# A change to a kernel

A Trainium2 kernel in raw Bass. Each change is traced through the code before it is run; then its result is given, and at the end why.

## The inputs

From the reference program:

~~~python
D_MODEL = 1024
BATCH = 1
SEQ = 512
DEPTH = 2
GRID_W = 64
CTX_LEN = 256
HEAD_DIM = 64
RET_HEADS = 4
RET_W = RET_HEADS * HEAD_DIM
ATT_Q_HEADS = 8
ATT_KV_HEADS = 2
ATT_GROUP = ATT_Q_HEADS // ATT_KV_HEADS
ATT_W = ATT_Q_HEADS * HEAD_DIM
KV_W = ATT_KV_HEADS * HEAD_DIM
CM_GROUPS = 4
CM_CH = 64
CM_W = CM_GROUPS * CM_CH
MIX_W = RET_W + ATT_W + CM_W
IN_SPLITS = (RET_W, RET_W, RET_W, RET_W, ATT_W, KV_W, KV_W, CM_W, CM_W)
IN_W = 4 * RET_W + ATT_W + 2 * KV_W + 2 * CM_W
CHUNK = 128
WINDOW = 128
BLOCK = 128
FFN_HID = -(-8 * D_MODEL // (3 * 256)) * 256
ROPE_BASE = 10000.0
AX_PAIRS = HEAD_DIM // 4
EPS = 1e-6
kernel_name = 'hymba_style_retention_swa_gmlp_dit_trunk'
F32 = jnp.float32
_drawn_inputs = setup_inputs
def setup_inputs(seed: int = 0) -> dict:
    key = jax.random.key(seed)
    ks = jax.random.split(key, 22)
    nrm = lambda k, shape, s: jax.random.normal(k, shape, F32) * s
    base_logit = jnp.log(jnp.exp2(5.0 + jnp.arange(RET_HEADS, dtype=F32)) - 1.0)
    return {
        'x': nrm(ks[0], (BATCH, SEQ, D_MODEL), 1.0),
        'c': nrm(ks[1], (BATCH, D_MODEL), 1.0),
        'ctx': nrm(ks[2], (BATCH, CTX_LEN, D_MODEL), 1.0),
        'c_ctx': nrm(ks[3], (D_MODEL,), 1.0),
        'w_mod': nrm(ks[4], (DEPTH, D_MODEL, 6 * D_MODEL), 0.5 * D_MODEL ** -0.5),
        'b_mod': nrm(ks[5], (DEPTH, 6 * D_MODEL), 0.02),
        'norm1_g': 1.0 + nrm(ks[6], (DEPTH, D_MODEL), 0.02),
        'norm2_g': 1.0 + nrm(ks[7], (DEPTH, D_MODEL), 0.02),
        'w_in': nrm(ks[8], (DEPTH, D_MODEL, IN_W), D_MODEL ** -0.5),
        'ret_decay_f': base_logit + nrm(ks[9], (DEPTH, RET_HEADS), 0.1),
        'ret_decay_b': base_logit + nrm(ks[10], (DEPTH, RET_HEADS), 0.1),
        'ret_norm_g': 1.0 + nrm(ks[11], (DEPTH, RET_W), 0.02),
        'attn_sink': nrm(ks[12], (DEPTH, ATT_Q_HEADS), 0.5),
        'cm_norm_g': 1.0 + nrm(ks[13], (DEPTH, CM_W), 0.02),
        'cm_w_s': nrm(ks[14], (DEPTH, CM_GROUPS, CHUNK, CHUNK), CHUNK ** -0.5),
        'cm_b_s': 1.0 + nrm(ks[15], (DEPTH, CM_GROUPS, CHUNK), 0.1),
        'w_out': nrm(ks[16], (DEPTH, MIX_W, D_MODEL), MIX_W ** -0.5),
        'w_gate': nrm(ks[17], (DEPTH, D_MODEL, FFN_HID), D_MODEL ** -0.5),
        'w_up': nrm(ks[18], (DEPTH, D_MODEL, FFN_HID), D_MODEL ** -0.5),
        'w_down': nrm(ks[19], (DEPTH, FFN_HID, D_MODEL), FFN_HID ** -0.5),
        'final_norm_g': 1.0 + nrm(ks[20], (D_MODEL,), 0.02),
    }
def setup_inputs(seed=0):
    import zlib
    import numpy as np
    out = dict(_drawn_inputs(seed))
    spreads = {}
    factors = {'norm1_g': 6.922,
     'norm2_g': 6.584,
     'ret_norm_g': 8.0,
     'attn_sink': 8.0,
     'cm_norm_g': 8.0,
     'cm_b_s': 3.667,
     'final_norm_g': 2.953}
    for name, (base, spread) in spreads.items():
        noise = np.random.default_rng([zlib.crc32(name.encode()), seed]).standard_normal(out[name].shape)
        drawn = base * np.exp(spread * noise) if base else spread * noise
        out[name] = __import__('jax').numpy.asarray(drawn.astype(out[name].dtype))
    for name, factor in factors.items():
        out[name] = (out[name] * factor).astype(out[name].dtype)
    return out
~~~

## The kernel

This version passes the check below. Parts that the changes do not touch are left out, as marked.

~~~python
from contextlib import ExitStack
import concourse.bass as bass
from concourse import mybir
F32 = mybir.dt.float32
F32R = mybir.dt.float32r
ALU = mybir.AluOpType
ACT = mybir.ActivationFunctionType
AX_X = mybir.AxisListType.X
P = 128
D = 1024
KC = D // P
DEPTH = 2
SX = 512
SC = 256
NT = SX + SC
HD = 64
EPS = 1e-6
SCALE = HD ** -0.5
FFN = 2816
FSTEPS = FFN // 256
IN_W = 2304
MASKED = -1e30
C_RQ, C_RK, C_RV, C_RG, C_AQ, C_AK, C_CU, C_CV = 0, 256, 512, 768, 1024, 1536, 1792, 2048
PANELS = ["rv", "rk", "akav", "rq", "cv", "cu", "aq0", "aq1", "rg"]
# ... lines 25 to 30 stand in the diff
K_ALL = 3458
DIST_W = 896
class Chain:
    def __init__(self, eng, sem):
        self.eng, self.sem, self.n, self.shift = eng, sem, 0, 0
    def then(self, ins):
        ins.then_inc(self.sem, 1)
        self.n += 1
        return ins
    def wait(self):
        self.eng.wait_ge(self.sem, self.n + self.shift)
    def link(self, ins):
        self.then(ins)
        self.wait()
        return ins
def trunk(nc, x, c, ctx_in, c_ctx, w_mod, b_mod, norm1_g, norm2_g, w_in, ret_decay_f, ret_decay_b, ret_norm_g,
          attn_sink, cm_norm_g, cm_w_s, cm_b_s, w_out, w_gate, w_up, w_down, final_norm_g, consts, out):
    stack = ExitStack()
    with stack:
# ... lines 50 to 52 left out
        def sem(name):
            if name not in sems:
                sems[name] = stack.enter_context(nc.semaphore(name))
            return sems[name]
        def overlay(specs, under=()):
            with ExitStack() as phase:
                for name, shape, dt in list(under) + list(specs):
                    t = phase.enter_context(nc.sbuf_tensor(name, shape, dt))
                    made[name] = t
            return [made[s[0]] for s in specs if not s[0].startswith("n")]
        made = {}
        K = sb("consts_sb", [P, K_ALL])
        xT = sb("xT", [P, KC, NT])
        zh = sb("zh", [P, KC, NT], F32R)
        zl = sb("zl", [P, KC, NT], F32R)
        raw = [sb(f"raw{i}", [P, 2048]) for i in range(2)]
        wh = [sb(f"wh{i}", [P, 2, 1024], F32R) for i in range(2)]
        wl = [sb(f"wl{i}", [P, 2, 1024], F32R) for i in range(2)]
        wsT = sb("wsT", [P, DEPTH, 512])
        bsb = sb("bsb", [P, DEPTH, 2, P])
        vcol = sb("vcol", [P, N_ROWS + N_BROWS])
# ... lines 74 to 78 left out
        lg = sb("lg", [P, 16])
        nlg = sb("nlg", [P, 16])
# ... lines 81 to 85 left out
        blk = K[:, K_BLK:K_BLK + P]
        sel = K[0:4, K_SEL:K_SEL + 2]
        dist = K[:, K_DIST:K_DIST + DIST_W]
# ... lines 89 to 100 left out
        overlay(norm_bufs)
        norm_later = tuple(made[n] for n in ("nsq", "nacc", "nrb", "nxz"))
# ... lines 103 to 120 stand in the diff
            ("hh", [P, 2, 2, NT], F32R), ("hl", [P, 2, 2, NT], F32R), ("gs", [P, NT], F32), ("hf", [P, NT], F32),
            ("raw_d", [P, 2048], F32), ("raw_m", [P, 2048], F32), ("wh_d", [P, 2, 1024], F32R),
            ("wl_d", [P, 2, 1024], F32R), ("wh_m", [P, 2, 1024], F32R), ("wl_m", [P, 2, 1024], F32R)])
        fz, = overlay([("fz", [P, KC, SX], F32)], under=[(n + "_f", s, d) for n, s, d in norm_bufs])
        otok, = overlay([("otok", [P, 4, D], F32)],
                        under=[(n + "_g", s, d) for n, s, d in norm_bufs] + [("fz_g", [P, KC, SX], F32)])
        ps = stack.enter_context(nc.psum_tensor("ps", [P, 8, 512], F32))
        def parts(l_or_w):
            return [(0, SX, 0)] + ([(SX, NT, 1)] if l_or_w else [])
# ... lines 130 to 135 left out
        A_IN = [0, NP_IN + 4 + FSTEPS]
        A_OUT = [a + NP_IN for a in A_IN]
        A_GATE = [a + 4 for a in A_OUT]
        N_MODB = 2 * NP_IN
        B_UP = [N_MODB, N_MODB + FSTEPS]
        J_IN, J_FFN = 4, 4 + NP_IN
# ... lines 142 to 148 left out
        def _(sp):
            def startup_panel(q):
                dst = [raw[0], raw[1], raw_s][q % 3]
# ... lines 152 to 161 left out
            rows = 0
            for v, n in ((norm1_g.rearrange("l (k p) -> (l k) p", p=P), 16), (norm2_g.rearrange("l (k p) -> (l k) p", p=P), 16),
                         (final_norm_g.rearrange("(k p) -> k p", p=P), 8), (ret_norm_g.rearrange("l (k p) -> (l k) p", p=P), 4),
                         (cm_norm_g.rearrange("l (k p) -> (l k) p", p=P), 4)):
                sp.dma_start(rows_a[rows:rows + n, :], v).then_inc(sem("ld_small"), 16)
# ... lines 167 to 209 left out
            def load_out(l, p):
                a_free(A_OUT[l] + p)
                dst = raw[0][:, :].rearrange("p (k n) -> p k n", k=KC)
                cols = slice(256 * p, 256 * p + 256)
                sp.dma_start(dst[:, 0:2, :], wout_v[l][:, 0:2, cols]).then_inc(sem(f"ld_out{l}"), 16)
                for part in range(2):
                    rows = w_out[l, 256 + 256 * part:512 + 256 * part, cols].rearrange("(k p) n -> p k n", p=HD)
# ... lines 217 to 248 left out
            for l in range(DEPTH):
# ... lines 250 to 255 left out
                sp.wait_ge(sem("use_a"), 2 * A_GATE[l])
# ... lines 257 to 270 left out
                             otok[:, t, 512 * half:512 * half + 512]).then_inc(sem("stored"), 16)
            sp.wait_ge(sem("stored"), 16 * 8)
        @block.gpsimd
        def _(pool):
            def lo(dst, src, hi, done):
                nc.gpsimd.tensor_tensor(dst, src, hi.bitcast(F32), ALU.subtract).then_inc(sem(done), 1)
            def raw_half(buf, h):
                return buf[:, :].rearrange("p (k j n) -> p j k n", k=KC, j=2)[:, h]
# ... lines 279 to 305 left out
            for l in range(DEPTH):
                if l:
                    norm(2, NT)
# ... lines 309 to 314 stand in the diff
                lo_b(B_UP[l], 0)
                lo_b(B_UP[l], 1)
# ... lines 317 to 337 left out
        def _(act):
            ch = Chain(act, sem("act_chain"))
            def copy(dst, src):
                return nc.scalar.activation(dst, src, ACT.Copy)
# ... lines 342 to 345 left out
            def hi_a(a, h, loaded, value, first=False):
# ... lines 347 to 349 left out
                else:
                    act.wait_ge(sem("use_a"), 2 * a + h - 1)
                copy(slot_half(wh[0], h), raw_half(raw[0], h)).then_inc(sem("hiA"), 1)
            def hi_modb(b, h, first=False):
# ... lines 354 to 356 left out
                else:
                    act.wait_ge(sem("use_b"), 2 * b + h - 1)
                copy(wh[1][:, h, :], raw[1][:, 1024 * h:1024 * h + 1024]).then_inc(sem("hiB"), 1)
            def hi_b(l, s, h):
                act.wait_ge(sem(f"ld_up{l}"), 16 * (s + 1))
                act.wait_ge(sem("use_b"), 2 * (B_UP[l] + s) + h - 1)
# ... lines 363 to 419 left out
            for l in range(DEPTH):
# ... lines 421 to 434 left out
                for p, name in enumerate(PANELS):
                    for h in range(2):
                        n = 2 * p + h
                        act.wait_ge(sem("use_a"), 2 * (a0 + p) + h + 1)
# ... lines 439 to 445 left out
                        if is_rope:
                            dst = {"rk": rk[:, h], "rq": rq[:, h], "akav": ak, "aq0": aq[:, h], "aq1": aq[:, 2 + h]}[name]
                            if ctx:
                                copy(dst[:, SX:NT], pc)
                            if rope_n >= 2:
                                act.wait_ge(sem(f"rope_done{l}"), rope_n - 1)
                            copy(rtmp[:, rope_n % 2, :], px).then_inc(sem(f"ev_in{l}"), 1)
                            rope_n += 1
                        else:
                            func = {"cv": ACT.Gelu_apprx_tanh, "cu": ACT.Gelu_apprx_tanh, "rg": ACT.Silu}.get(name, ACT.Copy)
                            dst = {"rv": vT[:, h], "akav": vT[:, 2], "cv": vT[:, h], "cu": cu[:, h], "rg": rg[:, h]}[name]
                            if name == "cv" and h == 0:
                                act.wait_ge(sem(f"vtr_mm{l}"), 3)
                            if ctx:
                                nc.scalar.activation(dst[:, SX:NT], pc, func)
                            nc.scalar.activation(dst[:, 0:SX], px, func).then_inc(sem(f"ev_in{l}"), 1)
                        if l == 0 and h == 0:
                            hi_modb(2 * p + 1, 0)
                            hi_modb(2 * p + 1, 1)
# ... lines 465 to 492 stand in the diff
                    nc.scalar.activation(TC[:, b, :], dist[:, 0:640], ACT.Exp, bias=blg[:, i:i + 1], scale=lg[:, i:i + 1])
                    if h:
# ... lines 495 to 513 stand in the diff
                def softmax(u):
                    i, kv = units[u]
                    wd = len(local(i)) * P + SC
# ... lines 517 to 525 left out
                def after(u):
                    nonlocal g
                    i, kv = units[u]
                    for kk in range(len(local(i)) + 2):
# ... lines 530 to 532 left out
                        copy(pT[:, kk, :], ps[:, 5 + g % 2, :]).then_inc(sem(f"at_pt{l}"), 1)
                        g += 1
                    if kv == 1:
                        act.wait_ge(sem(f"at_o{l}"), u + 1)
# ... lines 537 to 544 stand in the diff
                        a = A_OUT[l] + p + 1
                        if p < 3:
# ... lines 547 to 561 left out
                def chunk(s, h, par):
                    n = 2 * s + h
                    act.wait_ge(sem("use_b"), 2 * (B_UP[l] + s) + h + 1)
                    act.wait_ge(sem(f"ev_h{l}"), n + 1)
                    nc.scalar.activation(gs[:, 0:SX], ps[:, 3 * h, :], ACT.Silu).then_inc(sem(f"gs_rdy{l}"), 1)
                    if l == 0:
                        nc.scalar.activation(gs[:, SX:NT], ps[:, 3 * h + 2, 0:SC], ACT.Silu).then_inc(sem(f"gs_rdy{l}"), 1)
                    return n
                def chunk_hi(s, h, par):
                    n = 2 * s + h
                    act.wait_ge(sem(f"ev_h{l}"), n + 2)
                    copy(hh[:, par, h, 0:W], hf[:, 0:W]).then_inc(sem(f"hh_rdy{l}"), 1)
# ... lines 574 to 608 left out
        def _(dve):
# ... lines 610 to 616 left out
                dve.wait_ge(sem("mod_fin"), J + 1)
                b = vcol[:, bass.ds(N_ROWS + 4 * J, 4)].unsqueeze(2).to_broadcast([P, 4, 2])
                V.tensor_tensor(modcol[:, bass.ds(4 * J, 4), :],
                                ps[:, MODCOLS[0], 256:264].rearrange("p (i s) -> p i s", i=4), b, ALU.add).then_inc(sem("modcol_rdy"), 1)
# ... lines 621 to 629 left out
            def add_square(u, k, W):
                nsq, nacc = (norm_later if u else norm_start)[0:2]
                dve.wait_ge(sem("nsq_rdy"), 8 * u + k + 1)
                if k:
                    dve.wait_ge(sem("nacc_rdy"), 8 * u + k)
                    ins = V.tensor_tensor(nacc[:, 0:W], nacc[:, 0:W], nsq[:, k % 2, 0:W], ALU.add)
# ... lines 636 to 701 left out
            def norm(u, W):
# ... lines 703 to 706 left out
                if u < 4:
                    dve.wait_ge(sem("modcol_rdy"), (J_IN, J_FFN, 24, 24)[u])
# ... lines 709 to 716 left out
                if u == 4:
                    for k in range(KC):
                        V.scalar_tensor_tensor(fz[:, k, :], xT[:, k, 0:SX], vcol[:, R_NF + k:R_NF + k + 1], nrb[:, 0:SX],
                                               ALU.mult, ALU.mult).then_inc(sem("fz_rdy"), 1)
                    return
                sh = 48 * l + KC * (3 if second else 0)
                def lo(k):
                    if k in Z_DVE:
                        dve.wait_ge(sem("nzf_rdy"), 8 * u + k + 1)
                        dve.wait_ge(sem("zh_rdy"), 8 * u + k + 1)
                        V.tensor_tensor(zl[:, k, 0:W], nxz[:, k % 3, 0:W], zh[:, k, 0:W].bitcast(F32), ALU.subtract
                                        ).then_inc(sem("z_dve"), 1)
# ... lines 729 to 745 left out
            for l in range(DEPTH):
                W = NT if l == 0 else SX
                norm(2 * l, NT)
                def lo_modb(b):
                    for h in range(2):
# ... lines 751 to 756 stand in the diff
                for p, name in enumerate(PANELS):
                    for h in range(2):
                        if name in ("rk", "rq", "aq0", "aq1") or (name == "akav" and h == 0):
                            dst = {"rk": rk[:, h], "rq": rq[:, h], "akav": ak, "aq0": aq[:, h], "aq1": aq[:, 2 + h]}[name]
                            dve.wait_ge(sem(f"ev_in{l}"), 2 * p + h + 1)
# ... lines 762 to 765 left out
                            V.tensor_tensor(dst[:, 0:SX], dst[:, 0:SX], shuf[:, :], ALU.add).then_inc(sem(f"rope_done{l}"), 1)
                            rope_n += 1
                            dve.wait_ge(sem(f"rope_done{l}"), rope_n)
                        if l == 0 and 2 * p + h + 1 < N_MODB:
# ... lines 770 to 796 stand in the diff
                    for r in range(2):
                        src = ps[:, 5 + r, :] if s == 0 else ps[:, 7, SC * r:SC * r + SC]
                        dst = cmf[:, e % 2, 0:n]
                        g = vcol[:, R_CN + 2 * l + r:R_CN + 2 * l + r + 1]
                        bias = bsb[:, l, r, :].unsqueeze(1).to_broadcast([P, n // P, P])
                        ch.link(V.scalar_tensor_tensor(dst.rearrange("p (t q) -> p t q", q=P),
                                                       src.rearrange("p (t q) -> p t q", q=P), g, bias, ALU.mult, ALU.add))
                        V.tensor_tensor(dst, dst, cu[:, r, c0:c1], ALU.mult).then_inc(sem(f"cm_f{l}"), 1)
                        dve.wait_ge(sem(f"cm_hi{l}"), e + 1)
                        V.tensor_tensor(zl[:, 6 + r, c0:c1], dst, zh[:, 6 + r, c0:c1].bitcast(F32), ALU.subtract
# ... lines 807 to 817 stand in the diff
                    ch.link(V.tensor_tensor(T[:, b, 384:512], T[:, b, 384:512], eye, ALU.add))
# ... lines 819 to 825 stand in the diff
                    if h < 3:
                        table(h + 1)
                    for c, s in jobs:
                        n = (SX, SC)[s]
                        if s == 0 and c >= 4:
                            tab = TC[:, h % 2, P - P * (c - 4):P - P * (c - 4) + SX]
                        else:
                            off = 384 - P * (c - 4 * s)
                            tab = T[:, h % 2, off:off + n]
                        dve.wait_ge(sem(f"ret_sc{l}"), j + 1)
                        if j >= 3:
                            dve.wait_ge(sem(f"ret_pv{l}"), j - 2)
# ... lines 838 to 862 stand in the diff
                    return list(range(max(i - 1, 0), min(i + 1, 3) + 1)) if i < 4 else []
                def scores(u):
                    i, kv = units[u]
                    nl = P * len(local(i))
# ... lines 867 to 870 left out
                    for c in range(4):
                        hd = 4 * kv + c
                        dve.wait_ge(sem(f"at_sc{l}"), 4 * u + c + 1)
# ... lines 874 to 879 left out
                    V.tensor_tensor(stats[:, u % 2, 8:12], sinkb[:, 8 * l + 4 * kv:8 * l + 4 * kv + 4], stats[:, u % 2, 4:8],
                                    ALU.add).then_inc(sem(f"at_nb{l}"), 1)
                def weights(u):
                    i, kv = units[u]
# ... lines 884 to 891 left out
                def rest(u):
                    i, kv = units[u]
                    if kv:
                        dve.wait_ge(sem(f"at_hi{l}"), u // 2 + 1)
                        q = slice(P * i, P * i + P)
                        V.tensor_tensor(zl[:, 2:6, q], ps[:, 7, :].rearrange("p (c q) -> p c q", c=4),
# ... lines 898 to 906 stand in the diff
                        n = 2 * p + h
                        dve.wait_ge(sem("use_a"), 2 * (A_OUT[l] + p) + h + 1)
                        for c0, c1, s in parts(l == 0):
                            last = V.scalar_tensor_tensor(xT[:, n, c0:c1], ps[:, h + 2 * s, 0:c1 - c0],
# ... lines 911 to 974 left out
        def _(pe):
            MM, TR = nc.tensor.matmul, nc.tensor.transpose
# ... lines 977 to 988 left out
                last.then_inc(sem("mod_fin"), 1)
# ... lines 990 to 998 left out
            for k in range(KC):
                if k >= 2:
                    pe.wait_ge(sem("xt_evac"), k - 1)
                for t in range(6):
                    dst = ps[:, k % 2, P * t:P * t + P] if t < 4 else ps[:, 2 + k % 2, P * (t - 4):P * (t - 4) + P]
# ... lines 1004 to 1024 left out
            def three_pass(wt_h, wt_l, h, dsts, ctx, norm_u=None):
                for k in range(KC):
# ... lines 1027 to 1029 left out
                    for c0, c1, s in parts(ctx):
                        dst = dsts[s]
# ... lines 1032 to 1035 left out
            def panel_half(a, h, ctx, norm_u=None):
                pe.wait_ge(sem("loA"), 2 * a + h + 1)
                three_pass(wh[0], wl[0], h, (ps[:, h, :], ps[:, h + 2, 0:SC]), ctx, norm_u).then_inc(sem("use_a"), 1)
            for l in range(DEPTH):
# ... lines 1040 to 1042 left out
                def in_step(p, ctx, first=False):
                    for h in range(2):
                        if not first:
                            pe.wait_ge(sem(f"ev_in{l}"), 2 * p + h - 1)
                        panel_half(A_IN[l] + p, h, ctx, 2 * l if first and h == 0 else None)
                        if l == 0:
                            if h == 0 and not first:
                                mod_finish(J_IN + p - 1)
                            b = 2 * p + h
                            for hh_ in range(2):
                                pe.wait_ge(sem("lo_modb"), 2 * b + hh_ + 1)
                                last = mod_half(2 * h + hh_, wh[1][:, hh_, :], wl[1][:, hh_, :])
                                last.then_inc(sem("use_b"), 1)
# ... lines 1056 to 1067 stand in the diff
                    last.then_inc(sem(f"vtr_mm{l}"), 1)
# ... lines 1069 to 1080 stand in the diff
                        for t in range((4, 2)[s]):
                            for g2 in range(2):
                                cols = (0, SC * r)[s] + P * t
                                last = MM(ps[64 * g2:64 * g2 + 64, (5 + r, 7)[s], cols:cols + P],
                                          cvt[:, 4 * s + t, P * r + HD * g2:P * r + HD * g2 + HD],
                                          wsT[:, l, P * (2 * r + g2):P * (2 * r + g2) + P], start=True, stop=True)
                last.then_inc(sem("cm_mm"), 1)
# ... lines 1088 to 1094 stand in the diff
                    q = slice(0, SX) if s == 0 else slice(SX, NT)
                    if j >= 3:
# ... lines 1097 to 1099 left out
                def value(j):
                    h, c, s = jobs[j]
                    b = 64 * (h % 2)
                    n = (SX, SC)[s]
# ... lines 1104 to 1109 stand in the diff
                    last.then_inc(sem(f"ret_pv{l}"), 1)
                for j in range(len(jobs)):
                    score(j)
                    if j >= 2:
# ... lines 1114 to 1147 stand in the diff
                    i, kv = units[u]
                    chunks = local(i) + [4, 5]
# ... lines 1150 to 1160 left out
                    for kk, tile in enumerate(chunks):
                        pe.wait_ge(sem(f"at_pt{l}"), g0 + kk + 1)
                        last = MM(ps[64 * kv:64 * kv + 64, 7, :], vtok[:, tile, 256 + HD * kv:256 + HD * kv + HD], pT[:, kk, :],
                                  start=(kk == 0), stop=(kk == len(chunks) - 1))
# ... lines 1165 to 1174 stand in the diff
                            pe.wait_ge(sem(f"ev_out{l}"), 2 * p + h - 1)
                        panel_half(A_OUT[l] + p, h, l == 0)
# ... lines 1177 to 1186 left out
                def down(s, par):
# ... lines 1188 to 1190 left out
                    for n in range(KC):
                        w = slice(P * n, P * n + P)
                        for c0, c1, sc in parts(l == 0):
# ... lines 1194 to 1197 left out
                            dst = ps[:, (0, 6)[n % 2], :] if sc == 0 else ps[:, (2, 7)[n % 2], 0:SC]
# ... lines 1199 to 1203 left out
                def ffn_step(s, par, first=False):
# ... lines 1205 to 1209 left out
                    for h in range(2):
                        pe.wait_ge(sem("loA"), 2 * a + h + 1)
# ... lines 1212 to 1214 left out
                        last.then_inc(sem("use_a"), 1)
# ... lines 1216 to 1219 left out
                            pe.wait_ge(sem("modcol_rdy"), J_FFN + s)
                        last = three_pass(wh[1], wl[1], h, (ps[:, 3 * h + 1, :], ps[:, 3 * h + 2, SC:2 * SC]), l == 0)
                        last.then_inc(sem("use_b"), 1)
# ... lines 1223 to 1290 left out
~~~

## The check

Each version is built for the chip and then run in the instruction-level simulator with its race detector on. The run must end, and the outputs must be finite and agree with the reference within bounds. A version can fail by a data race, a semaphore race, a deadlock, NaN or inf, wrong values, a read of memory that it has not written, or a refusal by the build. The simulator fills memory that was never written with NaN and refuses most reads of bytes that still belong to an earlier tile.

## Change 1, to the kernel above

~~~diff
--- before.py
+++ after.py
@@ -25,6 +25,7 @@
 PANEL_COL = {"rv": C_RV, "rk": C_RK, "akav": C_AK, "rq": C_RQ, "cv": C_CV, "cu": C_CU, "rg": C_RG}
 NP_IN = len(PANELS)
 NP_CTX = 3
+V_AT, CV_AT = 3, 6
 R_N1, R_N2, R_NF, R_RN, R_CN, N_ROWS = 0, 16, 32, 40, 44, 48
 N_BROWS = DEPTH * 48
 K_EYE, K_ONES, K_BLK, K_SEL, K_MASK, K_MASK3, K_DIST, K_RC, K_RS = 0, 128, 256, 384, 386, 1026, 1538, 2434, 2946
@@ -103,18 +104,22 @@
         Z_DVE = (0, 4)
         Z_POOL = tuple(k for k in range(KC) if k not in Z_DVE)
         attn_base = [("aq", [P, 4, NT], F32), ("ak", [P, NT], F32), ("vtok", [P, 6, 384], F32)]
-        mix_base = attn_base + [("rq", [P, 2, NT], F32), ("rk", [P, 2, NT], F32), ("rg", [P, 2, NT], F32),
-                                ("cu", [P, 2, NT], F32)]
+        attn_base += [("rg", [P, 2, NT], F32)]
+        mix_base = attn_base + [("rq", [P, 2, NT], F32), ("rk", [P, 2, NT], F32), ("cu", [P, 2, NT], F32)]
         mixers = mix_base + [("cvt", [P, 6, 256], F32), ("vT", [P, 3, NT], F32), ("rtmp", [P, 2, SX], F32),
                              ("shuf", [P, SX], F32), ("cmst", [P, 2, 24], F32)]
-        aq, ak, vtok, rq, rk, rg, cu, cvt, vT, rtmp, shuf, cmst = overlay(mixers)
+        aq, ak, vtok, rg, rq, rk, cu, cvt, vT, rtmp, shuf, cmst = overlay(mixers)
         cmf = rtmp
         cmsq = vT[:, 0:2, :].rearrange("p a (t n) -> p (a t) n", n=256)
         T, TC, TD, Pm, osb = overlay([
             ("T", [P, 2, DIST_W], F32), ("TC", [P, 2, 640], F32), ("TD", [P, 640], F32), ("Pm", [P, 3, SX], F32),
             ("osb", [P, 2, NT], F32)],
             under=[(n + "_r", s, d) for n, s, d in mix_base])
-        oc, gsq = T[:, 0, 0:NT], T[:, 1, 0:NT]
+        gn = Pm[:, :, :].rearrange("p a n -> p (a n)").rearrange("p (a n) -> p a n", a=2)
+        oc, gsq = gn[:, 0, :], gn[:, 1, :]
+        aqh, aql = zh[:, 2:6, :], zl[:, 2:6, :]
+        akh, akl = (t[1][:, :, :].rearrange("p h n -> p (h n)")[:, 0:2 * NT].rearrange("p (g n) -> p g n", g=2)
+                    for t in (wh, wl))
         s_at, pT = overlay([("s_at", [P, 2, 4, 640], F32), ("pT", [P, 5, SX], F32)],
                            under=[(n + "_a", s, d) for n, s, d in attn_base])
         hh, hl, gs, hf, raw_d, raw_m, wh_d, wl_d, wh_m, wl_m = overlay([
@@ -309,6 +314,17 @@
                     with pool.Fori(A_IN[l] + 1, A_OUT[l] + 1) as a:
                         lo_a(a, 0)
                         lo_a(a, 1)
+                for kv in range(2):
+                    pool.wait_ge(sem(f"qk_hi{l}"), kv + 1)
+                    rows, rest = slice(HD * kv, HD * kv + HD), slice(HD - HD * kv, P - HD * kv)
+                    zeros = blk[rest, HD * kv:HD * kv + HD].unsqueeze(1).to_broadcast([HD, NT // HD, HD])
+                    for t in (akh, akl):
+                        nc.gpsimd.tensor_tensor(t[rest, kv, :].rearrange("p (a n) -> p a n", n=HD), zeros, zeros, ALU.subtract)
+                    lo(akl[rows, kv, :], ak[rows, :], akh[rows, kv, :], f"qk_lo{l}")
+                for q in range(4):
+                    W = NT if l == 0 else SX
+                    pool.wait_ge(sem(f"qk_hi{l}"), 3 + q)
+                    lo(aql[:, q, 0:W], aq[:, q, 0:W], aqh[:, q, 0:W], f"qk_lo{l}")
                 with pool.Fori(A_OUT[l] + 1, A_GATE[l] + 1) as a:
                     lo_a(a, 0)
                     lo_a(a, 1)
@@ -465,28 +481,24 @@
                         if l == 0 and h == 1 and p + 1 < NP_IN:
                             hi_modb(2 * p + 2, 0)
                             hi_modb(2 * p + 2, 1)
-                    if p == NP_CTX - 1:
+                        if p == NP_IN - 1 and h == 0:
+                            act.wait_ge(sem("cm_var"), l + 1)
+                            nc.scalar.activation(cmst[:, 1, 0:4 * (W // P)], cmst[:, 1, 0:4 * (W // P)], ACT.Sqrt
+                                                 ).then_inc(sem("cm_std"), 1)
+                    if p == V_AT:
                         for v in range(3):
                             act.wait_ge(sem(f"vtr_mm{l}"), v + 1)
                             cols = slice(P * v, P * v + P)
                             copy(vtok[:, 4:6, cols], ps[:, 7, 0:SC].rearrange("p (t n) -> p t n", t=2))
                             copy(vtok[:, 0:4, cols], ps[:, 5 + v % 2, :].rearrange("p (t n) -> p t n", t=4)).then_inc(sem(f"vtr_ev{l}"), 1)
-                for v in range(2):
-                    act.wait_ge(sem(f"vtr_mm{l}"), 4 + v)
-                    cols = slice(P * v, P * v + P)
-                    if l == 0:
-                        copy(cvt[:, 4:6, cols], ps[:, 7, 0:SC].rearrange("p (t n) -> p t n", t=2))
-                    copy(cvt[:, 0:4, cols], ps[:, 5 + v % 2, :].rearrange("p (t n) -> p t n", t=4)).then_inc(sem(f"vtr_ev{l}"), 1)
-                nt = W // P
-                act.wait_ge(sem("cm_var"), l + 1)
-                nc.scalar.activation(cmst[:, 1, 0:4 * nt], cmst[:, 1, 0:4 * nt], ACT.Sqrt).then_inc(sem("cm_std"), 1)
-                e = 0
-                for c0, c1, s in parts(l == 0):
-                    for r in range(2):
-                        act.wait_ge(sem(f"cm_f{l}"), e + 1)
-                        copy(zh[:, 6 + r, c0:c1], cmf[:, e % 2, 0:c1 - c0]).then_inc(sem(f"cm_hi{l}"), 1)
-                        e += 1
-                for h in range(4):
+                    if p == CV_AT:
+                        for v in range(2):
+                            act.wait_ge(sem(f"vtr_mm{l}"), 4 + v)
+                            cols = slice(P * v, P * v + P)
+                            if l == 0:
+                                copy(cvt[:, 4:6, cols], ps[:, 7, 0:SC].rearrange("p (t n) -> p t n", t=2))
+                            copy(cvt[:, 0:4, cols], ps[:, 5 + v % 2, :].rearrange("p (t n) -> p t n", t=4)).then_inc(sem(f"vtr_ev{l}"), 1)
+                def tables(h):
                     act.wait_ge(sem(f"T_arg{l}"), h + 1)
                     i, b = l * 4 + h, h % 2
                     nc.scalar.activation(T[:, b, :], T[:, b, :], ACT.Exp)
@@ -495,19 +507,44 @@
                         act.wait_ge(sem(f"T_done{l}"), h)
                     nc.scalar.activation(TD[:, :], dist[:, 0:640], ACT.Exp, bias=blg[:, 8 + i:9 + i],
                                          scale=nlg[:, 8 + i:9 + i]).then_inc(sem(f"T_exp{l}"), 1)
+                tables(0)
+                e = 0
+                for c0, c1, s in parts(l == 0):
+                    for r in range(2):
+                        act.wait_ge(sem(f"cm_f{l}"), e + 1)
+                        copy(zh[:, 6 + r, c0:c1], cmf[:, e % 2, 0:c1 - c0]).then_inc(sem(f"cm_hi{l}"), 1)
+                        e += 1
+                for h in range(4):
+                    if h:
+                        tables(h)
+                    else:
+                        act.wait_ge(sem("use_a"), 2 * A_OUT[l])
+                        act.wait_ge(sem("use_b"), 2 * B_UP[l])
+                        act.wait_ge(sem(f"rope_done{l}"), 9)
+                        for kv in range(2):
+                            rows = slice(HD * kv, HD * kv + HD)
+                            copy(akh[rows, kv, :], ak[rows, :]).then_inc(sem(f"qk_hi{l}"), 1)
+                        for q in range(4):
+                            copy(aqh[:, q, 0:W], aq[:, q, 0:W]).then_inc(sem(f"qk_hi{l}"), 1)
                     if h % 2:
                         r = h // 2
                         act.wait_ge(sem(f"ret_pv{l}"), (r + 1) * (16 if l == 0 else 12))
                         if l == 0:
                             copy(osb[:, r, SX:NT], ps[:, 6, 0:SC])
                         copy(osb[:, r, 0:SX], ps[:, 5, :]).then_inc(sem(f"osb_rdy{l}"), 1)
-                for r in range(2):
-                    act.wait_ge(sem(f"oc_rdy{l}"), r + 1)
-                    nc.scalar.activation(gsq[:, 0:W], oc[:, 0:W], ACT.Square).then_inc(sem(f"gsq_rdy{l}"), 1)
-                    act.wait_ge(sem(f"gvar_rdy{l}"), r + 1)
-                    nc.scalar.activation(gsq[:, 0:W], gsq[:, 0:W], ACT.Sqrt).then_inc(sem(f"gstd_rdy{l}"), 1)
-                    act.wait_ge(sem(f"ret_f{l}"), r + 1)
-                    copy(zh[:, r, 0:W], oc[:, 0:W]).then_inc(sem(f"ret_hi{l}"), 1)
+                gn_jobs = [(r, c0, c1) for r in range(2) for c0, c1, s in parts(l == 0)]
+                def gn_square(j):
+                    if j < len(gn_jobs):
+                        n = gn_jobs[j][2] - gn_jobs[j][1]
+                        act.wait_ge(sem(f"oc_rdy{l}"), j + 1)
+                        nc.scalar.activation(gsq[:, 0:n], oc[:, 0:n], ACT.Square).then_inc(sem(f"gsq_rdy{l}"), 1)
+                def gn_root(j):
+                    if j < len(gn_jobs):
+                        r, c0, c1 = gn_jobs[j]
+                        act.wait_ge(sem(f"gvar_rdy{l}"), j + 1)
+                        nc.scalar.activation(gsq[:, 0:c1 - c0], gsq[:, 0:c1 - c0], ACT.Sqrt).then_inc(sem(f"gstd_rdy{l}"), 1)
+                        act.wait_ge(sem(f"ret_f{l}"), j + 1)
+                        copy(zh[:, r, c0:c1], oc[:, 0:c1 - c0]).then_inc(sem(f"ret_hi{l}"), 1)
                 blocks = list(range(4)) + ([4, 5] if l == 0 else [])
                 units = [(i, kv) for i in blocks for kv in range(2)]
                 g = 0
@@ -537,8 +574,10 @@
                         copy(zh[:, 2:6, P * i:P * i + P], ps[:, 7, :].rearrange("p (c q) -> p c q", c=4)).then_inc(sem(f"at_hi{l}"), 1)
                 for u in range(len(units)):
                     softmax(u)
+                    gn_square(u)
                     if u:
                         after(u - 1)
+                    gn_root(u)
                 after(len(units) - 1)
                 for p in range(4):
                     for h in range(2):
@@ -751,6 +790,26 @@
                         dve.wait_ge(sem("hiB"), 2 * b + h + 1)
                         V.tensor_tensor(wl[1][:, h, :], raw[1][:, 1024 * h:1024 * h + 1024], wh[1][:, h, :].bitcast(F32),
                                         ALU.subtract).then_inc(sem("lo_modb"), 1)
+                nt = W // P
+                G = 4 * nt
+                cv = cvt[:, 0:nt, :].rearrange("p t (g d) -> p (t g) d", d=HD)
+                sq = cmsq[:, 0:nt, :].rearrange("p t (g d) -> p (t g) d", d=HD)
+                def wide(i):
+                    return cmst[:, i, 0:G].unsqueeze(2).to_broadcast([P, G, HD])
+                def gate_norm(stage):
+                    if stage == 0:
+                        dve.wait_ge(sem(f"vtr_ev{l}"), 5)
+                        ch.link(V.tensor_reduce(cmst[:, 0, 0:G], cv, AX_X, ALU.add))
+                        ch.link(V.tensor_scalar(cmst[:, 0, 0:G], cmst[:, 0, 0:G], 1.0 / HD, None, ALU.mult))
+                        ch.link(V.tensor_tensor(cv, cv, wide(0), ALU.subtract))
+                    elif stage == 1:
+                        ch.link(V.tensor_tensor(sq, cv, cv, ALU.mult))
+                        ch.link(V.tensor_reduce(cmst[:, 1, 0:G], sq, AX_X, ALU.add))
+                        V.tensor_scalar(cmst[:, 1, 0:G], cmst[:, 1, 0:G], 1.0 / HD, EPS, ALU.mult, ALU.add).then_inc(sem("cm_var"), 1)
+                    elif stage == 3:
+                        dve.wait_ge(sem("cm_std"), l + 1)
+                        ch.link(V.reciprocal(cmst[:, 1, 0:G], cmst[:, 1, 0:G]))
+                        V.tensor_tensor(cv, cv, wide(1), ALU.mult).then_inc(sem("cm_vn"), 1)
                 if l == 0:
                     lo_modb(0)
                 rope_n = 0
@@ -770,27 +829,19 @@
                             lo_modb(2 * p + h + 1)
                         if l == 0 and h == 0 and p:
                             mod_add(J_IN + p - 1)
+                        if p > CV_AT:
+                            gate_norm(2 * (p - CV_AT - 1) + h)
                     if l == 0:
                         mod_copy("use_b", 4 * p + 4)
                 if l == 0:
                     mod_add(J_IN + NP_IN - 1)
-                nt = W // P
-                G = 4 * nt
-                dve.wait_ge(sem(f"vtr_ev{l}"), 5)
-                cv = cvt[:, 0:nt, :].rearrange("p t (g d) -> p (t g) d", d=HD)
-                sq = cmsq[:, 0:nt, :].rearrange("p t (g d) -> p (t g) d", d=HD)
-                def wide(i):
-                    return cmst[:, i, 0:G].unsqueeze(2).to_broadcast([P, G, HD])
-                ch.link(V.tensor_reduce(cmst[:, 0, 0:G], cv, AX_X, ALU.add))
-                ch.link(V.tensor_scalar(cmst[:, 0, 0:G], cmst[:, 0, 0:G], 1.0 / HD, None, ALU.mult))
-                ch.link(V.tensor_tensor(cv, cv, wide(0), ALU.subtract))
-                ch.link(V.tensor_tensor(sq, cv, cv, ALU.mult))
-                ch.link(V.tensor_reduce(cmst[:, 1, 0:G], sq, AX_X, ALU.add))
-                V.tensor_scalar(cmst[:, 1, 0:G], cmst[:, 1, 0:G], 1.0 / HD, EPS, ALU.mult, ALU.add).then_inc(sem("cm_var"), 1)
-                dve.wait_ge(sem("cm_std"), l + 1)
-                ch.link(V.reciprocal(cmst[:, 1, 0:G], cmst[:, 1, 0:G]))
-                V.tensor_tensor(cv, cv, wide(1), ALU.mult).then_inc(sem("cm_vn"), 1)
+                def table(h):
+                    i, b = l * 4 + h, h % 2
+                    ch.link(V.tensor_scalar(T[:, b, :], dist, lg[:, i:i + 1], None, ALU.mult))
+                    V.scalar_tensor_tensor(T[:, b, :], dist, nlg[:, 8 + i:9 + i], T[:, b, :], ALU.mult, ALU.min
+                                           ).then_inc(sem(f"T_arg{l}"), 1)
                 dve.wait_ge(sem("cm_mm"), l + 1)
+                table(0)
                 e = 0
                 for c0, c1, s in parts(l == 0):
                     n = c1 - c0
@@ -807,11 +858,6 @@
                                         ).then_inc(sem(f"cm_lo{l}"), 1)
                         e += 1
                         dve.wait_ge(sem(f"cm_lo{l}"), e)
-                def table(h):
-                    i, b = l * 4 + h, h % 2
-                    ch.link(V.tensor_scalar(T[:, b, :], dist, lg[:, i:i + 1], None, ALU.mult))
-                    V.scalar_tensor_tensor(T[:, b, :], dist, nlg[:, 8 + i:9 + i], T[:, b, :], ALU.mult, ALU.min
-                                           ).then_inc(sem(f"T_arg{l}"), 1)
                 def table_end(h):
                     b = h % 2
                     dve.wait_ge(sem(f"T_exp{l}"), h + 1)
@@ -819,7 +865,6 @@
                     V.tensor_tensor(TC[:, b, :], TC[:, b, :], TD[:, :], ALU.add).then_inc(sem(f"T_done{l}"), 1)
                     dve.wait_ge(sem(f"T_done{l}"), h + 1)
                 jobs = [(c, 0) for c in range(6)] + ([(c, 1) for c in (4, 5)] if l == 0 else [])
-                table(0)
                 j = 0
                 for h in range(4):
                     table_end(h)
@@ -838,25 +883,33 @@
                         V.scalar_tensor_tensor(Pm[:, j % 3, 0:n], ps[:, j % 3, 0:n], SCALE, tab, ALU.mult, ALU.mult
                                                ).then_inc(sem(f"ret_p{l}"), 1)
                         j += 1
-                for r in range(2):
-                    dve.wait_ge(sem(f"gmean_mm{l}"), r + 1)
-                    for c0, c1, s in parts(l == 0):
-                        last = V.tensor_tensor(oc[:, c0:c1], osb[:, r, c0:c1], ps[:, (7, 4)[s], 0:c1 - c0], ALU.subtract)
-                    last.then_inc(sem(f"oc_rdy{l}"), 1)
-                    dve.wait_ge(sem(f"gvar_mm{l}"), r + 1)
-                    for c0, c1, s in parts(l == 0):
-                        last = V.tensor_scalar(gsq[:, c0:c1], ps[:, (7, 4)[s], 0:c1 - c0], EPS, None, ALU.add)
-                    last.then_inc(sem(f"gvar_rdy{l}"), 1)
-                    dve.wait_ge(sem(f"gstd_rdy{l}"), r + 1)
-                    ch.link(V.reciprocal(gsq[:, 0:W], gsq[:, 0:W]))
-                    ch.link(V.tensor_tensor(oc[:, 0:W], oc[:, 0:W], gsq[:, 0:W], ALU.mult))
-                    g = vcol[:, R_RN + 2 * l + r:R_RN + 2 * l + r + 1]
-                    V.scalar_tensor_tensor(oc[:, 0:W], oc[:, 0:W], g, rg[:, r, 0:W], ALU.mult, ALU.mult
-                                           ).then_inc(sem(f"ret_f{l}"), 1)
-                    dve.wait_ge(sem(f"ret_hi{l}"), r + 1)
-                    V.tensor_tensor(zl[:, r, 0:W], oc[:, 0:W], zh[:, r, 0:W].bitcast(F32), ALU.subtract
-                                    ).then_inc(sem(f"ret_lo{l}"), 1)
-                    dve.wait_ge(sem(f"ret_lo{l}"), r + 1)
+                gn_jobs = [(r, c0, c1) for r in range(2) for c0, c1, s in parts(l == 0)]
+                def gn_centre(j):
+                    if j < len(gn_jobs):
+                        r, c0, c1 = gn_jobs[j]
+                        dve.wait_ge(sem(f"gmean_mm{l}"), j + 1)
+                        V.tensor_tensor(oc[:, 0:c1 - c0], osb[:, r, c0:c1], ps[:, 4, 0:c1 - c0], ALU.subtract
+                                        ).then_inc(sem(f"oc_rdy{l}"), 1)
+                def gn_scale(j):
+                    if j < len(gn_jobs):
+                        r, c0, c1 = gn_jobs[j]
+                        n = c1 - c0
+                        dve.wait_ge(sem(f"gvar_mm{l}"), j + 1)
+                        V.tensor_scalar(gsq[:, 0:n], ps[:, 4, 0:n], EPS, None, ALU.add).then_inc(sem(f"gvar_rdy{l}"), 1)
+                        dve.wait_ge(sem(f"gstd_rdy{l}"), j + 1)
+                        ch.link(V.reciprocal(gsq[:, 0:n], gsq[:, 0:n]))
+                        ch.link(V.tensor_tensor(oc[:, 0:n], oc[:, 0:n], gsq[:, 0:n], ALU.mult))
+                        g = vcol[:, R_RN + 2 * l + r:R_RN + 2 * l + r + 1]
+                        V.scalar_tensor_tensor(oc[:, 0:n], oc[:, 0:n], g, rg[:, r, c0:c1], ALU.mult, ALU.mult
+                                               ).then_inc(sem(f"ret_f{l}"), 1)
+                def gn_lo(j):
+                    if 0 <= j < len(gn_jobs):
+                        r, c0, c1 = gn_jobs[j]
+                        dve.wait_ge(sem(f"ret_f{l}"), j + 1)
+                        dve.wait_ge(sem(f"ret_hi{l}"), j + 1)
+                        V.tensor_tensor(zl[:, r, c0:c1], oc[:, 0:c1 - c0], zh[:, r, c0:c1].bitcast(F32), ALU.subtract
+                                        ).then_inc(sem(f"ret_lo{l}"), 1)
+                        dve.wait_ge(sem(f"ret_lo{l}"), j + 1)
                 blocks = list(range(4)) + ([4, 5] if l == 0 else [])
                 units = [(i, kv) for i in blocks for kv in range(2)]
                 def local(i):
@@ -898,9 +951,12 @@
                                         zh[:, 2:6, q].bitcast(F32), ALU.subtract).then_inc(sem(f"at_lo{l}"), 1)
                 for u in range(len(units)):
                     scores(u)
+                    gn_lo(u - 1)
+                    gn_centre(u)
                     weights(u)
                     if u:
                         rest(u - 1)
+                    gn_scale(u)
                 rest(len(units) - 1)
                 for p in range(4):
                     for h in range(2):
@@ -1056,12 +1112,13 @@
                 in_step(0, True, first=True)
                 with pe.Fori(1, NP_CTX) as p:
                     in_step(p, True)
+                in_step(NP_CTX, l == 0)
                 def to_tokens(v, slot, ctx, order):
                     pe.wait_ge(sem(f"ev_in{l}"), order)
                     if v:
                         pe.wait_ge(sem(f"vtr_ev{l}"), v)
                     if l == 0:
-                        pe.wait_ge(sem("modcol_rdy"), J_IN + (NP_CTX - 1 if v < 3 else NP_IN))
+                        pe.wait_ge(sem("modcol_rdy"), J_IN + (V_AT if v < 3 else CV_AT))
                     for t in range(6 if ctx else 4):
                         dst = ps[:, 5 + (v % 3) % 2, P * t:P * t + P] if t < 4 else ps[:, 7, P * (t - 4):P * (t - 4) + P]
                         last = TR(dst, vT[:, slot, P * t:P * t + P], eye)
@@ -1069,12 +1126,15 @@
                 for v in range(3):
                     to_tokens(v, v, True, 6)
                 pe.wait_ge(sem(f"vtr_ev{l}"), 3)
-                with pe.Fori(NP_CTX, NP_IN) as p:
+                with pe.Fori(V_AT + 1, CV_AT + 1) as p:
+                    in_step(p, l == 0)
+                for v in range(2):
+                    to_tokens(3 + v, v, l == 0, 10)
+                pe.wait_ge(sem(f"vtr_ev{l}"), 5)
+                with pe.Fori(CV_AT + 1, NP_IN) as p:
                     in_step(p, l == 0)
                 if l == 0:
                     mod_finish(J_IN + NP_IN - 1)
-                for v in range(2):
-                    to_tokens(3 + v, v, l == 0, 18)
                 pe.wait_ge(sem("cm_vn"), l + 1)
                 for s in range(2 if l == 0 else 1):
                     for r in range(2):
@@ -1088,7 +1148,6 @@
                 jobs = [(h, c, s) for h in range(4) for c, s in
                         [(c, 0) for c in range(6)] + ([(c, 1) for c in (4, 5)] if l == 0 else [])]
                 pe.wait_ge(sem(f"rope_done{l}"), 9)
-                pe.wait_ge(sem(f"cm_lo{l}"), 4 if l == 0 else 2)
                 def score(j):
                     h, c, s = jobs[j]
                     b, r = 64 * (h % 2), h // 2
@@ -1104,6 +1163,8 @@
                     first = c == (0, 4)[s]
                     if h == 2 and first and s == 0:
                         pe.wait_ge(sem(f"osb_rdy{l}"), 1)
+                    if j == 0:
+                        pe.wait_ge(sem(f"cm_lo{l}"), 4 if l == 0 else 2)
                     pe.wait_ge(sem(f"ret_p{l}"), j + 1)
                     last = MM(ps[b:b + 64, 5 + s, 0:n], vtok[:, c, HD * h:HD * h + HD], Pm[:, j % 3, 0:n],
                               start=first, stop=(c == 5))
@@ -1114,34 +1175,41 @@
                         value(j - 2)
                 value(len(jobs) - 2)
                 value(len(jobs) - 1)
-                for r in range(2):
-                    pe.wait_ge(sem(f"osb_rdy{l}"), r + 1)
-                    if r:
-                        pe.wait_ge(sem(f"gvar_rdy{l}"), r)
-                    for c0, c1, s in parts(l == 0):
-                        last = MM(ps[:, (7, 4)[s], 0:c1 - c0], blk, osb[:, r, c0:c1], start=True, stop=True)
-                    last.then_inc(sem(f"gmean_mm{l}"), 1)
-                    pe.wait_ge(sem(f"gsq_rdy{l}"), r + 1)
-                    for c0, c1, s in parts(l == 0):
-                        last = MM(ps[:, (7, 4)[s], 0:c1 - c0], blk, gsq[:, c0:c1], start=True, stop=True)
-                    last.then_inc(sem(f"gvar_mm{l}"), 1)
+                gn_jobs = [(r, c0, c1) for r in range(2) for c0, c1, s in parts(l == 0)]
+                def gn_mean(j):
+                    if j < len(gn_jobs):
+                        r, c0, c1 = gn_jobs[j]
+                        pe.wait_ge(sem(f"osb_rdy{l}"), r + 1)
+                        if j:
+                            pe.wait_ge(sem(f"gvar_rdy{l}"), j)
+                        MM(ps[:, 4, 0:c1 - c0], blk, osb[:, r, c0:c1], start=True, stop=True).then_inc(sem(f"gmean_mm{l}"), 1)
+                def gn_var(j):
+                    if j < len(gn_jobs):
+                        n = gn_jobs[j][2] - gn_jobs[j][1]
+                        pe.wait_ge(sem(f"gsq_rdy{l}"), j + 1)
+                        MM(ps[:, 4, 0:n], blk, gsq[:, 0:n], start=True, stop=True).then_inc(sem(f"gvar_mm{l}"), 1)
                 blocks = list(range(4)) + ([4, 5] if l == 0 else [])
                 units = [(i, kv) for i in blocks for kv in range(2)]
-                pe.wait_ge(sem(f"ret_lo{l}"), 2)
+                pe.wait_ge(sem(f"osb_rdy{l}"), 2)
+                pe.wait_ge(sem(f"qk_lo{l}"), 6)
                 def local(i):
                     return list(range(max(i - 1, 0), min(i + 1, 3) + 1)) if i < 4 else []
                 def scores(u):
                     i, kv = units[u]
-                    b = 64 * kv
                     loc = local(i)
                     nl = P * len(loc)
                     for c in range(4):
                         if 4 * u + c >= 2:
                             pe.wait_ge(sem(f"at_max{l}"), 4 * u + c - 1)
-                        q = aq[b:b + 64, c, P * i:P * i + P]
+                        blk_q = slice(P * i, P * i + P)
+                        areas = [(ps[:, 2 * (c % 2) + 1, 0:SC], slice(SX, NT))]
                         if loc:
-                            MM(ps[:, 2 * (c % 2), SX - nl:SX], q, ak[b:b + 64, P * loc[0]:P * loc[0] + nl], start=True, stop=True)
-                        MM(ps[:, 2 * (c % 2) + 1, 0:SC], q, ak[b:b + 64, SX:NT], start=True, stop=True).then_inc(sem(f"at_sc{l}"), 1)
+                            areas.insert(0, (ps[:, 2 * (c % 2), SX - nl:SX], slice(P * loc[0], P * loc[0] + nl)))
+                        for dst, keys in areas:
+                            MM(dst, aqh[:, c, blk_q], akh[:, kv, keys], start=True, stop=False)
+                            MM(dst, aqh[:, c, blk_q], akl[:, kv, keys], start=False, stop=False)
+                            last = MM(dst, aql[:, c, blk_q], akh[:, kv, keys], start=False, stop=True)
+                        last.then_inc(sem(f"at_sc{l}"), 1)
                 g = 0
                 def values(u):
                     nonlocal g
@@ -1165,10 +1233,13 @@
                     last.then_inc(sem(f"at_o{l}"), 1)
                 for u in range(len(units)):
                     scores(u)
+                    gn_mean(u)
                     if u:
                         values(u - 1)
+                    gn_var(u)
                 values(len(units) - 1)
                 pe.wait_ge(sem(f"at_lo{l}"), len(blocks))
+                pe.wait_ge(sem(f"ret_lo{l}"), len(gn_jobs))
                 def out_step(p, first=False):
                     for h in range(2):
                         if not first:
~~~

### Trace

1. The hunks in order.
 - Constants `V_AT, CV_AT = 3, 6`.
 - `rg` moves into `attn_base`; `oc`/`gsq` move from `T` to `Pm`; `aqh`/`aql` are views of `zh`/`zl[:, 2:6]`, `akh`/`akl` of `wh[1]`/`wl[1]`.
 - Pool: zero fills of `akh`/`akl` and six `lo` with `qk_lo`, after waits on `qk_hi`.
 - ACT: token copies at p=3 and p=6, Sqrt inside panel 8, `tables(0)` before the `cm_hi` copies, `qk_hi` copies, group norm split into jobs among the attention units.
 - DVE: `gate_norm` stages in panels 7 and 8, `table(0)` earlier, `gn_centre`/`gn_scale`/`gn_lo`.
 - PE: panel 3 before the transposes, `cv` transposes after panel 6 with order 10 instead of 18, the `cm_lo` wait moved into `value(0)`, group norm on bank 4, scores in three passes.

2. Overlay bytes per partition. New `attn_base`: `aq` 12288 + `ak` 3072 + `vtok` 9216 + `rg` 6144 = 30720. `mix_base` adds 3×6144, giving 49152. `T` is 49152–56320, `TC` to 61440, `TD` to 64000, `Pm` to 70144, `osb` to 76288. `s_at` is 30720–51200 and `pT` 51200–61440. Does attention overwrite the late group norm? It needs `rg`, `osb` and `Pm`, all outside 30720–61440. `Pm` holds 1536 floats, so each of `oc` and `gsq` gets 768. The unpacking order matches the new list.

3. `table(0)` before the gate loop: does it hit live data? `cvt` is 49152–55296, `vT` to 64512, `rtmp` (`cmf`) from 64512. `T[:, 0]` lies on `cvt`, last read by the `cm_mm` matmuls, and `dve.wait_ge(sem("cm_mm"), l + 1)` precedes it. `TC` and `TD` lie on `vT`; its transposes ended before `vtr_ev` 5 and its use as `sq` ended before `cm_var`. `TD` ends at 64000, below `cmf`. `Pm` overlaps `cmf` but is written after the gate loop. Clean.

4. New split operands. ACT waits `use_a` ≥ 2·9 = 18 (l=0) and `use_b` ≥ 2·18 = 36; PE posts 2·9 and 4·9, so `z` and `wh[1]`/`wl[1]` have been consumed. For l=1, 36 + 22 = 58 = 2·29. `rope_done` 9 counts rk 2, ak 1, rq 2, aq 4. Who fills the other half of `akh`? For kv=0 `rest` is 64:128, for kv=1 it is 0:64; the difference of `zeros` with itself fills 12×64 = 768 columns. ACT's rows are the complementary ones. The last `lo` calls span all 128 partitions, and the Trainium skill's page "GPSIMD Engine Reference" has each core start its share of the next instruction only after its share of the previous one, so `qk_lo` 6 covers the fills. `at_hi` overwrites `zh[:, 2:6]` for block i only after `at_o` of kv=1, which follows that block's scores. The site of the next `hi_b` is not printed.

5. Transposes. ev_in 6 covers panels 0–2 and ev_in 10 covers panels 0–4, so `vT` is filled. `cv` at p=4 waits `vtr_mm` 3, which PE posts after panel 3. `modcol_rdy` J_IN+3 and J_IN+6 equal the finishes made inside panels 3 and 6. The banks of `mod_half` are not printed.

6. Gate norm: p=7 gives stages 0 and 1, p=8 gives 2 and 3. `cm_var` comes in p=7, h=1; ACT's Sqrt in p=8, h=0 posts `cm_std`; DVE's stage 3 in p=8, h=1 consumes it and posts `cm_vn`. DVE's `lo_modb(17)` needs `hi_modb(17)`, which ACT issues before that Sqrt. No cycle.

7. What left with order 18? The old `to_tokens(3 + v, v, l == 0, 18)` made PE wait `ev_in` ≥ 18, meaning every panel evacuation was finished. Panel 8 (`rg`) uses banks 0 and 2 for h=0, 1 and 3 for h=1 (`ps[:, h, :], ps[:, h + 2, 0:SC]`). The 17th evacuation precedes `cm_std` on ACT; the 18th is issued after that Sqrt. The retention scores then write banks j % 3, as DVE's `ps[:, j % 3, 0:n]` shows. Which waits remain between panel 8 and score 1?
 - Panel 8, h=1 waits `ev_in` 2·8+1−1 = 16.
 - `mod_finish` is l=0 only, and its body is partly unseen.
 - `cm_vn` comes from DVE stage 3, which depends on `cm_std`. That covers evacuation 17 only.
 - `rope_done` 9 was met at panel 7.
 - `score(j)` waits under `if j >= 3`; nothing for j = 0, 1, 2.
 - The `cm_lo` wait now sits in `value(0)`, after scores 0, 1 and 2.

8. Following bank by bank. Score 0 writes bank 0: ACT's read of it was evacuation 17, ordered through Sqrt, `cm_std`, `cm_vn`. Score 2 writes bank 2: ACT's h=0 context read preceded the same point. Score 1 writes bank 1 while ACT's `nc.scalar.activation(dst[:, 0:SX], px, func)` for `rg`, h=1, reads bank 1, with its `ev_in` 18 never awaited. Could DVE carry that order? DVE takes `ev_in` only for rope names, and `rg` is none. For l=1, where no modulation work exists, the printed path has no edge at all. Formerly the removed 18, and again the `cm_lo` wait (after `cm_hi` on ACT), gave the edge. The twelve or eight tokens-by-group matmuls of `cm_mm` only take time; they order nothing. The Trainium skill's PSUM page lists a TensorE write against a ScalarE read of one bank and quadrant as a collision and requires a semaphore.

9. Correction to step 8: the gate matmul count is 16 in the main area plus 8 for context when l=0. It changes nothing.

10. Group norm in attention. Jobs are 4 (l=0) or 2 (l=1), units 12 or 8. Bank 4 alternates: mean, `oc_rdy`, `gsq_rdy`, variance, `gvar_rdy`, next mean, each awaited. `oc` of job j+1 is written after `gn_lo(j)`, which awaited `ret_hi`. PE's `osb_rdy` 2 means all `Pm` reads by `value` ended before `gmean_mm` 1. In unit u, ACT's square precedes `after(u-1)`, and PE's variance follows `values(u-1)`, so no wait cycle appears. `ret_lo` is awaited with 4 or 2 before the output projection.

11. Weighing. Layout, operand splits, gate stages and group norm close. The open place is bank 1: ACT's last `rg` evacuation against PE's second retention score, after loss of the `ev_in` 18 edge and postponement of `cm_lo`. It is missing on every schedule, although the timing may usually favour the reader; a detector working from semaphore order should report it. The remaining doubt is how far the detector relies on timing, and the few unprinted lines. The forecast is a data race in PSUM.

Verdict before the run: it fails with a data race (chance of passing: 14 in 100).

### Result

The version failed with a data race.

~~~text
PsumBankConflict: PSUM bank conflict (core 0): PE WRITE(ps) and the earlier DVE READ(ps) both use PSUM bank 7, partitions 0-31, and nothing orders them: the earlier instruction is DVE instruction #182 and engine PE is only synchronized with DVE instructions through #181.
Prior Instruction I-2709 : DVE TensorTensor wait:S[mod_fin]>=13 out=[dt.float32@modcol_set+96:[[192, 128], [1, 8]]] in=[dt.float32@ps_set+3840:[[4096, 128], [1, 8]], dt.float32@vcol_set+96:[[144, 128], [1, 4], [0, 2]]] op=AluOpType.add  update:S[modcol_rdy]++1
Current Instruction I-5433 :  PE Matmult out=[dt.float32@ps_set+3584:[[4096, 64], [1, 128]]] in=[dt.float32@wsT_set:[[1024, 128], [1, 128]], dt.float32@cvt_set+1024:[[1536, 128], [1, 64]]] start_tensor_calc=True stop_tensor_calc=True tile_size=(128, 64) tile_position=(0, 0) 
~~~

## Trying a fix

The message sets PE's first gate matmul, ps offset 3584 (bank 7, columns 0-127), against DVE #182, reading offset 3840 (bank 7, columns 256-263). Its wait `mod_fin` >= 13 makes it `mod_add(J_IN + NP_IN - 1)`, J = 12. Formerly DVE ran it before the whole gate norm, so `cm_vn` covered it. The change posts `cm_vn` in panel 8, h=1, ahead of that `mod_add`; PE's `cm_vn` wait no longer reaches it. PE needs the read's own count: start at 4, nine panels, so `modcol_rdy` 13. Waiting before the matmuls keeps the early gate norm. The same slip, a lost edge to a last reader, stands in step 8: score 1 writes bank 1 without `ev_in` 18. That wait is restored before the scores.

~~~diff
--- before.py
+++ after.py
@@ -1136,4 +1136,6 @@
                 if l == 0:
                     mod_finish(J_IN + NP_IN - 1)
+                if l == 0:
+                    pe.wait_ge(sem("modcol_rdy"), J_IN + NP_IN)
                 pe.wait_ge(sem("cm_vn"), l + 1)
                 for s in range(2 if l == 0 else 1):
@@ -1149,4 +1151,5 @@
                         [(c, 0) for c in range(6)] + ([(c, 1) for c in (4, 5)] if l == 0 else [])]
                 pe.wait_ge(sem(f"rope_done{l}"), 9)
+                pe.wait_ge(sem(f"ev_in{l}"), 2 * NP_IN)
                 def score(j):
                     h, c, s = jobs[j]
~~~

The `modcol_rdy` 13 wait orders the final modulation read before any gate write to bank 7; DVE reaches it because `mod_finish` has already posted `mod_fin` 13. The `ev_in` 18 wait orders ACT's last `rg` reads before the retention scores, and ACT posts it without needing them. Neither closes a cycle. The risk left is a further fault in the long rearrangement that the first stop hid, especially around left-out lines for `wh[1]` and attention. Chance of passing: 77 in 100.

The patched version failed with a data race.

~~~text
RaceCondition: Serialization hazard (Pool instruction with Q7 core 4 reading SBUF partitions 64-79 then Pool instruction with Q7 core 0 reading SBUF partitions 64-79): the earlier instruction is Pool instruction #31 and engine Pool is only synchronized with Pool instructions through #29 when the current instruction issues; two Q7 cores both reading, or both writing, the same 16 SBUF partitions at the same time can corrupt data and hang the Pool engine (seen on trn2 hardware). Make the Pool engine wait for the earlier instruction's completion before it issues the current one.
Earlier instruction:
I-422 :  PL TensorTensor wait:S[hiA]>=R[Pool_tmp_419] out=[dt.float32r@wl0_set+1024:[[2048, 128], [1, 1024]]] in=[dt.float32@raw0_set+128:[[2048, 128], [256, 8], [1, 128]], dt.float32@wh0_set+1024:[[2048, 128], [1, 1024]]] op=AluOpType.subtract  update:S[loA]++1
Current instruction:
[cut]
~~~

### A second try, on top of the first

The first fault is gone: the gate matmuls precede `cm_f`, `cm_hi` and `qk_hi` in layer 0, and the run got that far. Another fault, which it hid, now shows. Pool #31, a full-height `lo_a`, has core 4 on partitions 64-79. The current instruction is cut, but core 0 there fits the new fill with `rest` 64:128, counted from its start. Pool knows itself only through #29, loA 18, by way of `use_a` 18 and `qk_hi`; #31 is loA 20, half 1 of `A_OUT`. Step 4 wrongly let per-core order suffice. Pool must wait `loA` 2·A_OUT+2 before the fills. The slip recurs where full-height `aql` follows `akl` on 64:128; `qk_lo` 2 orders that. Between the half-height operations cores 0-3 keep to matching 16-partition groups.

~~~diff
--- before.py
+++ after.py
@@ -315,4 +315,5 @@
                         lo_a(a, 0)
                         lo_a(a, 1)
+                pool.wait_ge(sem("loA"), 2 * A_OUT[l] + 2)
                 for kv in range(2):
                     pool.wait_ge(sem(f"qk_hi{l}"), kv + 1)
@@ -322,4 +323,5 @@
                         nc.gpsimd.tensor_tensor(t[rest, kv, :].rearrange("p (a n) -> p a n", n=HD), zeros, zeros, ALU.subtract)
                     lo(akl[rows, kv, :], ak[rows, :], akh[rows, kv, :], f"qk_lo{l}")
+                pool.wait_ge(sem(f"qk_lo{l}"), 2)
                 for q in range(4):
                     W = NT if l == 0 else SX
~~~

Both waits count increments of Pool instructions already issued, so neither can deadlock, and each stands where the instruction height changes from full to half or back. Later Pool increments of both semaphores come after these waits, so the counts do not race. After the full-height `aql` work, `lo_a` keeps the same mapping. What remains is a fault in the split scores, the interleaved group norm or layer 1, which the run has likely not reached. Chance of passing: 77 in 100.

The patched version passed the check.

The pass confirms the lost bank 7 edge and the Pool hazard, and the patch cures both; it was not run on a chip. The first try's "PE's first gate matmul" is false: it is the first on the context side, after 16 that write banks 5 and 6. The `ev_in` 18 and `qk_lo` 2 waits were not tested alone. The `ev_in` wait gives up any overlap of score 0 with the last evacuation, though only bank 1 needs it.

## Why change 1 failed

The Trainium skill's PSUM page decides the first: a TensorE write and a VectorE read of one bank and quadrant need ordering even at disjoint columns. If they overlap on a chip, it gives `PSUM_COLLISION`, and the reader mostly gets wrong data (not run). Before the change, `to_tokens` waited for `modcol_rdy` ≥ `J_IN + NP_IN`.

The second message gives its rule: two Q7 cores must not both read, or both write, the same 16 partitions at once. The old printed Pool work was full-height.

The trace in hindsight. The forecast had the right kind of failure by a wrong cause: steps 7, 8 and 11 blame bank 1, score 1 against the last `rg` evacuation, where the first message names bank 7.

Step 7 asked "What left with order 18?" and followed `ev_in` alone; the same removed call also carried `modcol_rdy` 13. Step 5 checked the new 7 and 10 correctly but never asked who now supplies 13.

Step 4 used the order of each core's own shares to show that `qk_lo` 6 covers the fills, and that holds. It did not ask which core serves a partition when the start moves from 0 to 64, and step 11 counted the operand splits as closed. The second message's current instruction is cut, so that it is the fill is inferred from core 0 on partitions 64-79 and the printed code.

Step 11 also counted the gate stages as closed, though stage 3 now posts `cm_vn` before the last `mod_add`, which it formerly followed.

Step 8 has a false count, "twelve or eight tokens-by-group matmuls": there are 16 + 8 at l=0 and 16 at l=1; step 9 corrects it.

The bank 1 doubt appears sound by the printed lines. The patched version closes it with `pe.wait_ge(sem(f"ev_in{l}"), 2 * NP_IN)`, which is 18; no run reported that pair. Steps 5 and 7 left unseen modulation lines open.

To carry over. When a call is moved earlier and its wait counts are lowered, list every semaphore count of the old call that was lowered (here `ev_in` 18 and `modcol_rdy` 13), and find what now orders each later PSUM write against the reads those counts covered. When Pool instructions change their start partition, recount which Q7 core serves each group of 16, and put a completion wait where a different core takes over a group that an earlier Pool instruction may still be using and no wait yet orders the two.
